# A change to a kernel

A Trainium2 kernel in raw Bass. Each change is traced through the code before it is run; then its result is given, and at the end why.

## The inputs

From the reference program:

~~~python
D_MODEL = 2048
BATCH = 1
SEQ = 256
DEPTH = 2
N_META = 16
BLOCK = 128
META_PAD = BLOCK - N_META
SB_HEADS = 8
SB_HEAD_DIM = 128
SB_W = SB_HEADS * SB_HEAD_DIM
MLA_HEADS = 8
Q_LORA = 512
KV_LORA = 256
NOPE_DIM = 128
ROPE_DIM = 64
V_DIM = 128
MLA_W = MLA_HEADS * V_DIM
ROPE_THETA = 10000.0
D_FF = 5632
CONV_W = 3
EPS = 1e-6
IN_WIDTHS = (SB_W, SB_W, SB_W, Q_LORA, KV_LORA, ROPE_DIM, D_MODEL, D_MODEL)
D_IN = SB_W * 3 + Q_LORA + KV_LORA + ROPE_DIM + 2 * D_MODEL
kernel_name = "hybrid_stickbreak_mla_convglu"
_drawn_inputs = setup_inputs
def setup_inputs(seed: int = 0) -> dict:
    key = jax.random.key(seed)
    ks = jax.random.split(key, 20)
    f32 = jnp.float32
    def nrm(k, shape, scale):
        return jax.random.normal(k, shape, f32) * scale
    def gain(k, shape):
        return 1.0 + 0.02 * jax.random.normal(k, shape, f32)
    return {
        "x": nrm(ks[0], (BATCH, SEQ, D_MODEL), 1.0),
        "meta_tokens": nrm(ks[1], (N_META, D_MODEL), 1.0),
        "norm_mix": gain(ks[2], (DEPTH, D_MODEL)),
        "w_in": nrm(ks[3], (DEPTH, D_MODEL, D_IN), D_MODEL ** -0.5),
        "q_norm": gain(ks[4], (DEPTH, Q_LORA)),
        "w_uq": nrm(ks[5], (DEPTH, Q_LORA, MLA_HEADS * (NOPE_DIM + ROPE_DIM)), Q_LORA ** -0.5),
        "kv_norm": gain(ks[6], (DEPTH, KV_LORA)),
        "w_ukv": nrm(ks[7], (DEPTH, KV_LORA, MLA_HEADS * (NOPE_DIM + V_DIM)), KV_LORA ** -0.5),
        "w_sb_out": nrm(ks[8], (DEPTH, SB_W, D_MODEL), SB_W ** -0.5),
        "w_mla_out": nrm(ks[9], (DEPTH, MLA_W, D_MODEL), MLA_W ** -0.5),
        "w_o": nrm(ks[10], (DEPTH, D_MODEL, D_MODEL), D_MODEL ** -0.5),
        "norm_ffn": gain(ks[11], (DEPTH, D_MODEL)),
        "w_up": nrm(ks[12], (DEPTH, D_MODEL, 2 * D_FF), D_MODEL ** -0.5),
        "conv_w": nrm(ks[13], (DEPTH, CONV_W, 2 * D_FF), CONV_W ** -0.5),
        "conv_b": nrm(ks[14], (DEPTH, 2 * D_FF), 0.02),
        "w_down": nrm(ks[15], (DEPTH, D_FF, D_MODEL), D_FF ** -0.5),
        "final_norm": gain(ks[16], (D_MODEL,)),
    }
def setup_inputs(seed=0):
    import zlib
    import numpy as np
    out = dict(_drawn_inputs(seed))
    spreads = {}
    factors = {'norm_mix': 4.095,
     'q_norm': 8.0,
     'kv_norm': 8.0,
     'norm_ffn': 2.799,
     'conv_b': 2.814,
     'final_norm': 2.895}
    for name, (base, spread) in spreads.items():
        noise = np.random.default_rng([zlib.crc32(name.encode()), seed]).standard_normal(out[name].shape)
        drawn = base * np.exp(spread * noise) if base else spread * noise
        out[name] = __import__('jax').numpy.asarray(drawn.astype(out[name].dtype))
    for name, factor in factors.items():
        out[name] = (out[name] * factor).astype(out[name].dtype)
    return out
~~~

## The kernel

This version passes the check below. Parts that the changes do not touch are left out, as marked.

~~~python
from contextlib import ExitStack
import numpy as np
import concourse.bass as bass
from concourse import mybir
F32 = mybir.dt.float32
F32R = mybir.dt.float32r
ALU = mybir.AluOpType
ACT = mybir.ActivationFunctionType
AX_X = mybir.AxisListType.X
P = 128
D_MODEL, SEQ, N_META, DEPTH = 2048, 256, 16, 2
HEADS, HEAD_DIM = 8, 128
# ... lines 13 to 15 left out
C = D_MODEL // P
CQ, CKV = Q_LORA // P, KV_LORA // P
FF = D_FF // P
PHASES = 2
FP = FF // PHASES
DK = FP // 2
# ... lines 22 to 24 left out
FULL, MINI, DOWN = (8, 8), (8, 4), (6, 5)
A_SLOTS = CQ + CKV + 1
B_SLOTS, B_UNITS = 4, 7
C_SLOTS, C_UNITS = 6, 8
# ... lines 29 to 40 left out
class Layer:
    def __init__(self, n):
# ... lines 43 to 47 left out
        slots = [A_SLOTS, B_SLOTS * HEADS, C_SLOTS * C // 2, C]
        units = [A_SLOTS, B_UNITS * HEADS, C_UNITS * C // 2, C]
        for _ in range(PHASES):
            slots += [2 * FP, 2 * C]
            units += [2 * FP, C]
        g = [n * sum(slots) + sum(slots[:i]) for i in range(len(slots) + 1)]
        u = [n * sum(units) + sum(units[:i]) for i in range(len(units) + 1)]
        self.slot_a, self.slot_b, self.slot_c, self.slot_d = g[:4]
        self.unit_a, self.unit_b, self.unit_c, self.unit_d = u[:4]
        self.slot_up, self.slot_down = g[4:8:2], g[5:8:2]
# ... lines 58 to 75 left out
def slot_sizes(g):
    for ly in LAYERS:
        if g < ly.slots:
            if ly.slot_b <= g < ly.slot_c and (g - ly.slot_b) % B_SLOTS == 3:
                return MINI
            if any(first <= g < first + 2 * C for first in ly.slot_down):
                return DOWN
            return FULL
def wait_above_zero(eng, sem, value):
    if not isinstance(value, int) or value > 0:
        eng.wait_ge(sem, value)
# ... lines 87 to 90 left out
def ahead(split, base, step, s, i):
    at = base + s + 2
    where = at + step * i
    sizes = slot_sizes(where) if isinstance(i, int) else slot_sizes(at + step)
    if sizes is None:
        return lambda e: None
    if isinstance(i, int):
        return lambda e: split(where, 0, 0, e, sizes)
    return lambda e: split(at, step, i, e, sizes)
def trunk(nc, xt, w_lat, w_qkv, w_mini, w_mix, w_out, w_up, w_down, vecs, consts, out):
    with ExitStack() as ctx:
        def sb(name, shape, dt):
            return ctx.enter_context(nc.sbuf_tensor(name, shape, dt))
        def sem(name):
            return ctx.enter_context(nc.semaphore(name))
        x = sb("x", [P, C, T], F32)
        xg_hi = sb("xg_hi", [P, C, T], F32R)
        xg_lo = sb("xg_lo", [P, C, T], F32R)
        act_r = sb("act_r", [P, 64, T], F32R)
        o_hi, o_lo = act_r[:, 0:16], act_r[:, 16:32]
        mg_hi, mg_lo = act_r[:, 32:48], act_r[:, 48:64]
        mid_hi, mid_lo = act_r[:, 0:FP], act_r[:, FP:2 * FP]
        lat_hi, lat_lo = act_r[:, 32:38], act_r[:, 38:44]
        q_hi, q_lo, k_hi, k_lo = (act_r[:, 44 + i] for i in range(4))
        qn_hi, qn_lo, kn_hi, kn_lo = (act_r[:, 48 + i] for i in range(4))
        qr_hi, qr_lo, kr_hi, kr_lo = (act_r[0:ROPE, 52 + i] for i in range(4))
        vflat = act_r[:, 56:64].rearrange("p a b -> p (a b)")
        sv_hi, sv_lo, mv_hi, mv_lo = (vflat[:, 384 * i:384 * (i + 1)] for i in range(4))
        prob_r = sb("prob_r", [P, 4 * SB_W], F32R)
        sp_hi, sp_lo, w_hi, w_lo = (prob_r[:, SB_W * i:SB_W * (i + 1)] for i in range(4))
        pa_hi, pa_lo = prob_r[0:16, 0:T], prob_r[0:16, T:2 * T]
        pb_hi, pb_lo = prob_r[:, 2 * T:2 * T + 384], prob_r[:, 2 * T + 384:2 * T + 768]
        raw = sb("raw", [P, 2, 16, P], F32)
        ws_hi = sb("ws_hi", [P, 4, 8, P], F32R)
        ws_lo = sb("ws_lo", [P, 4, 8, P], F32R)
        tmp = sb("tmp", [P, 7, T + 4], F32)
        ev = [tmp[:, 0, 0:T], tmp[:, 1, 0:T]]
        v_f, vm_f = tmp[:, 2, 0:T], tmp[:, 3, 0:T]
        rope_a, rope_b = tmp[0:ROPE, 4, 0:T], tmp[0:ROPE, 5, 0:T]
        att = sb("att", [P, 3 * SB_W], F32)
        sa, spf, prob = (att[:, SB_W * i:SB_W * (i + 1)] for i in range(3))
        con_f = att[:, 0:K_R]
        acc = sb("acc", [P, T], F32)
        acc_q, acc_kv = sa[:, 0:T], spf[:, 0:T]
        sq = sb("sq", [P, T], F32)
        ms = sb("ms", [P, T], F32)
        r_main = sb("r_main", [P, T], F32)
        r_q = sb("r_q", [P, T], F32)
        r_kv = sb("r_kv", [P, T], F32)
        rope_q = sb("rope_q", [P, T], F32)
        small = sb("small", [P, 12], F32)
        mx, nmx, sums, rs = (small[:, 3 * i:3 * i + 3] for i in range(4))
        vec = sb("vec", [P, V_FINAL + C], F32)
        con = sb("con", [P, P + P + T], F32)
        x_sq = tmp[:].rearrange("p a b -> p (a b)")[:, 0:4 * T].rearrange("p (k t) -> p k t", t=T)
        ident, ones, rope_t = con[:, 0:P], con[:, P:2 * P], con[:, 2 * P:2 * P + T]
        con_r = sb("con_r", [P, K_R], F32R)
        id_r, tri_r, none_r = con_r[:, 0:P], con_r[:, K_TRI:K_TRI + P], con_r[:, K_ONE:K_ONE + P]
        sbm_r, mlm_r = con_r[:, K_SBM:K_SBM + SB_W], con_r[:, K_MLM:K_MLM + MLA_W + 16]
        U0, U1, U2, SS, SM, PB, PV, VT = (
            ctx.enter_context(nc.psum_tensor(n, [P, 512], F32))
# ... lines 152 to 161 stand in the diff
        tile_hi = sem("tile_hi")
        tile_split = sem("tile_split")
        sq_done, sq_added = sem("sq_done"), sem("sq_added")
        ssq_summed, ms_ready, ln_done, r0_ready, newton, r_ready = (
            sem(n) for n in ("ssq_summed", "ms_ready", "ln_done", "r0_ready", "newton", "r_ready"))
        conr_ready, init_done = sem("conr_ready"), sem("init_done")
        lat_hi_done, lat_split = sem("lat_hi_done"), sem("lat_split")
        kr_parts, kr_f, kr_hi_done, kr_split = sem("kr_parts"), sem("kr_f"), sem("kr_hi_done"), sem("kr_split")
        ropeq_ready = sem("ropeq_ready")
        q_hi_done, q_split, k_hi_done, k_split = (sem(n) for n in ("q_hi_done", "q_split", "k_hi_done", "k_split"))
        qn_hi_done, qn_split, kn_hi_done, kn_split = (
            sem(n) for n in ("qn_hi_done", "qn_split", "kn_hi_done", "kn_split"))
        qr_f, qr_hi_done, qr_split = sem("qr_f"), sem("qr_hi_done"), sem("qr_split")
        sv_t, sv_hi_done, sv_split = sem("sv_t"), sem("sv_hi_done"), sem("sv_split")
        mv_t, mv_hi_done, mv_split = sem("mv_t"), sem("mv_hi_done"), sem("mv_split")
        sb_scores, sp_act, sp_f, sp_hi_done, sp_split = (
            sem(n) for n in ("sb_scores", "sp_act", "sp_f", "sp_hi_done", "sp_split"))
        sb_cum, w_f, w_hi_d, w_spl, sb_pv = (sem(n) for n in ("sb_cum", "w_f", "w_hi_d", "w_spl", "sb_pv"))
        mla_scores, mx_ready, nmx_ready, p_exp, rs_ready, p_norm, p_t = (
            sem(n) for n in ("mla_scores", "mx_ready", "nmx_ready", "p_exp", "rs_ready", "p_norm", "p_t"))
        p_hi_done, p_split, mla_pv = sem("p_hi_done"), sem("p_split"), sem("mla_pv")
        osb_hi, osb_split = sem("osb_hi"), sem("osb_split")
        om_hi, om_split = sem("om_hi"), sem("om_split")
        gate_ready = sem("gate_ready")
        mg_f, mg_hi_done, mg_split = sem("mg_f"), sem("mg_hi_done"), sem("mg_split")
        acc_zero = sem("acc_zero")
        cv0, cv1, cv2 = sem("conv_tap0"), sem("conv_tap1"), sem("conv_tap2")
        silu_done = sem("silu_done")
        mid_f, mid_hi_done, mid_split = sem("mid_f"), sem("mid_hi_done"), sem("mid_split")
        gain_done, y_ready, y_pool = sem("gain_done"), sem("y_ready"), sem("y_pool")
        def scale_part(eng, part):
            tiles = slice(4 * part, 4 * part + 4)
            r = r_main[:, N_META:T].rearrange("p (o t) -> p o t", o=1).to_broadcast([P, 4, SEQ])
            return eng.tensor_tensor(x[:, tiles, N_META:T], x[:, tiles, N_META:T], r, ALU.mult).then_inc(
                y_pool if part == 3 else y_ready, 1)
# ... lines 197 to 219 stand in the diff
            for ly in LAYERS:
# ... lines 221 to 244 stand in the diff
                sp.dma_start(out[:, tiles], x[:, tiles, N_META:T]).then_inc(stored, 16)
            sp.wait_ge(stored, 64)
        @block.tensor
        def _(pe):
            def mm3(dst, a, b, start, stop):
                pe.matmul(dst, a[0], b[0], start=start, stop=False, skip_group_check=True)
                pe.matmul(dst, a[0], b[1], start=False, stop=False, skip_group_check=True)
                return pe.matmul(dst, a[1], b[0], start=False, stop=stop, skip_group_check=True)
            def half(base, step, i, e):
                pe.wait_ge(w_split, 2 * base + e + 1 + 2 * step * i)
                return (2 * base + e) % 4
            def bank_free(base, step, i, back=2):
                wait_above_zero(pe, unit_evac, base + 1 - back + step * i)
            def weights(b, t):
                return ws_hi[:, b, t, :], ws_lo[:, b, t, :]
            def unit(ly, bank, slot, unit0, step, ustep, i, src, lo_col, first_wait=None, sizes=FULL, back=2):
                bank_free(unit0, ustep, i, back)
                k = 0
                for e in range(2):
                    b = half(slot, step, i, e)
                    for t in range(sizes[e]):
                        if first_wait:
                            first_wait(k)
                        last = mm3(bank[:, 0:T - lo_col], weights(b, t), (src[0][:, k, lo_col:T], src[1][:, k, lo_col:T]),
                                   start=k == 0, stop=k == sum(sizes) - 1)
                        k += 1
                    last.then_inc(w_used, 1)
            def ssq(norm, squares, lo_col, *parts):
# ... lines 273 to 279 left out
            def latents(ly):
                for s in range(A_SLOTS):
# ... lines 282 to 285 left out
                    unit(ly, A_BANKS[s], ly.slot_a + s, ly.unit_a + s, 0, 0, 0, (xg_hi, xg_lo),
                         ly.qs if s < CQ else 0, wait, back=2 if s < 2 else 3)
                    if s == (1 if ly.n == 0 else 0):
                        if ly.n == 0:
                            pe.wait_ge(ones_loaded, 16)
# ... lines 291 to 294 left out
            def project(ly, h, s):
                if s < 3:
                    unit(ly, U[s % 2], ly.slot_b + s, ly.unit_b + s, B_SLOTS, B_UNITS, h, (xg_hi, xg_lo),
# ... lines 298 to 300 left out
                for u, (bank, l0, nk, lo_col) in enumerate(((U1, 0, CQ, ly.qs), (U0, 0, CQ, ly.qs), (PB, CQ, CKV, 0), (U2, CQ, CKV, 0))):
# ... lines 302 to 307 left out
                    if u % 2 == 0:
                        b, t = half(ly.slot_b + 3, B_SLOTS, h, u // 2), 0
# ... lines 310 to 315 left out
            def sb_score(ly, h):
                tiles, width = ly.sb_tiles()
# ... lines 318 to 321 left out
                for k0, kn, q0, qn, col in tiles:
# ... lines 323 to 325 left out
            def turn(bank, src, tiles, done):
                for i, (k0, kn) in enumerate(tiles):
                    last = pe.transpose(bank[0:kn, P * i:P * i + P], src[:, k0:k0 + kn], ident)
# ... lines 329 to 337 left out
            def mla_score(ly, h):
# ... lines 339 to 342 left out
                t0 = M_T0 + (16 if ly.last else 0)
                pe.matmul(SM[:, 0:M_T0], id_r, mlm_r[:, 0:M_T0], start=True, stop=False, skip_group_check=True)
                pe.matmul(SM[:, M_T0:MLA_W], id_r, mlm_r[:, t0:t0 + 16], start=False, stop=False, skip_group_check=True)
# ... lines 346 to 351 left out
            def sb_cumsum(ly, h):
                tiles, _ = ly.sb_tiles()
                pe.wait_ge(sp_split, ly.head + h + 1)
                for a, (_, kn, q0, _, col) in enumerate(tiles):
                    for k0b, knb, q0b, qnb, colb in tiles[a:]:
# ... lines 357 to 370 left out
            def mla_turn(ly, h):
                pe.wait_ge(p_norm, 3 * (ly.head + h + 1))
                tiles = ly.mla_tiles()
                for b, (k, q) in enumerate(((1, 1), (1, 2), (2, 2))):
                    k0, col = MLA_TILES[k][0], tiles[q][3]
                    pe.transpose(PB[:, P * b:P * b + P], prob[:, col + k0:col + k0 + P], ident)
                for q0, qn, _, col in tiles:
# ... lines 378 to 389 left out
            def mix_pair(ly, i, between=(None, None, None)):
                slot, un = ly.slot_c, ly.unit_c
                for s in range(4):
                    unit(ly, U[s % 2], slot + s, un + s, C_SLOTS, C_UNITS, i, (xg_hi, xg_lo), ly.qs,
# ... lines 394 to 396 left out
                for s in range(4):
                    pe.wait_ge((osb_split, om_split)[s % 2], ly.head + HEADS)
                    bank_free(un + 4 + s, C_UNITS, i)
                    b = half(slot + 4 + s // 2, C_SLOTS, i, s % 2)
# ... lines 401 to 412 left out
            for ly in LAYERS:
# ... lines 414 to 439 left out
                with pe.Fori(0, C // 2) as i:
                    for s in range(2):
                        wait = (lambda k: pe.wait_ge(mg_split, C * ly.n + k + 1)) if s == 0 else None
                        unit(ly, U[s], ly.slot_d + s, ly.unit_d + s, 2, 2, i, (mg_hi, mg_lo), ly.qs, wait)
                for ph in range(PHASES):
                    def up_pair(j, with_ssq=False):
                        for s in range(2):
                            wait = (lambda k: pe.wait_ge(tile_split, ly.xs + k + 1)) if s == 0 else None
                            unit(ly, U[s], ly.slot_up[ph] + s, ly.unit_up[ph] + s, 2, 2, j, (xg_hi, xg_lo), ly.qs, wait)
                            if with_ssq and s == 0:
                                ssq(ly.norm + 3, ly.sq + CQ + CKV + C, ly.qs)
                    if ph == 0:
                        up_pair(0, True)
                        with pe.Fori(1, FP) as j:
                            up_pair(j)
                    else:
                        with pe.Fori(0, FP) as j:
                            up_pair(j)
                    with pe.Fori(0, C // 2) as i:
                        for s in range(2):
                            m = s
                            bank_free(ly.unit_down[ph] + m, 2, i)
                            k = 0
                            for half_n in range(4):
                                slot = ly.slot_down[ph] + 2 * m + half_n // 2
                                b = half(slot, 4, i, half_n % 2)
                                for t in range(DOWN[half_n % 2]):
                                    if s == 0:
                                        pe.wait_ge(mid_split, FF * ly.n + FP * ph + k + 1)
                                    last = mm3(U[m][:, 0:T - ly.fo], weights(b, t),
                                               (mid_hi[:, k, ly.fo:T], mid_lo[:, k, ly.fo:T]), k == 0, k == FP - 1)
                                    k += 1
                                last.then_inc(w_used, 1)
            ssq(4 * DEPTH, LAYERS[-1].sq + CQ + CKV + 2 * C, N_META)
        @block.scalar
# ... lines 475 to 481 stand in the diff
                act.activation(ws_hi[:, n % 4, 0:sizes[e]], raw[:, slot % 2, t0:t0 + sizes[e]],
                               ACT.Copy).then_inc(w_hi_done, 1)
            def hi(dst, src, ready, count, done):
                act.wait_ge(ready, count)
                act.activation(dst, src, ACT.Copy).then_inc(done, 1)
            def tile_gain(m, col, ready, count, lo_col):
                act.wait_ge(ready, count)
                act.activation(xg_hi[:, m, lo_col:T], x[:, m, lo_col:T], ACT.Copy,
                               scale=vec[:, bass.ds(m + col, 1)]).then_inc(tile_hi, 1)
            def inv_rms(norm, dst, lo_col):
                act.wait_ge(ms_ready, norm + 1)
                act.activation(dst[:, lo_col:T], ms[:, lo_col:T], ACT.Ln).then_inc(ln_done, 1)
                act.wait_ge(ln_done, norm + 1)
                act.activation(dst[:, lo_col:T], dst[:, lo_col:T], ACT.Exp, scale=-0.5).then_inc(r0_ready, 1)
            def before_q(ly, h):
                _, w = ly.sb_tiles()
                H = ly.head + h
                act.wait_ge(sb_scores, H + 1)
                act.activation(sa[:, 0:w], SS[:, 0:w], ACT.Abs).then_inc(sp_act, 1)
                act.wait_ge(sp_act, 3 * H + 1)
                act.activation(sa[:, 0:w], sa[:, 0:w], ACT.Exp, scale=-1.0).then_inc(sp_act, 1)
                act.wait_ge(sp_act, 3 * H + 2)
                act.activation(sa[:, 0:w], sa[:, 0:w], ACT.Ln, bias=1.0).then_inc(sp_act, 1)
                hi(sp_hi[:, 0:w], spf[:, 0:w], sp_f, H + 1, sp_hi_done)
                ahead(w_half, ly.slot_b, B_SLOTS, 3, h)(1)
            def after_q(ly, h, W):
                _, w = ly.sb_tiles()
                H = ly.head + h
                act.wait_ge(nmx_ready, H + 1)
                for i, (q0, qn, kn, col) in enumerate(ly.mla_tiles()):
                    last = act.activation(prob[0:qn, col:col + kn], SM[0:qn, col:col + kn], ACT.Exp,
                                          bias=nmx[0:qn, i:i + 1], accum_out=sums[0:qn, i:i + 1])
                last.then_inc(p_exp, 1)
# ... lines 515 to 519 left out
            def after_k(ly, h):
# ... lines 521 to 523 left out
                act.activation(pb_hi, PB[:, 0:384], ACT.Copy).then_inc(p_hi_done, 1)
            def after_v(ly, h):
                hi(o_hi[:, h + HEADS, ly.qs:T], PV[:, 0:T - ly.qs], mla_pv, ly.head + h + 1, om_hi)
            def project(ly, h, s, between=None):
                H = ly.head + h
                W = ahead(w_half, ly.slot_b, B_SLOTS, s, h)
# ... lines 530 to 541 left out
                    hi(qn_hi[:, ly.qs:T], ev[0][:, ly.qs:T], unit_evac, u + 4, qn_hi_done)
                    hi(qr_hi[:, ly.qs:T], rope_a[:, ly.qs:T], qr_f, H + 1, qr_hi_done)
                    W(0)
                    hi(sv_hi, VT[:, 0:384], sv_t, H + 1, sv_hi_done)
                    hi(kn_hi, ev[1], unit_evac, u + 6, kn_hi_done)
            def head(ly, h):
                before_q(ly, h - 1)
                project(ly, h, 0, after_q)
                project(ly, h, 1)
                after_k(ly, h - 1)
                project(ly, h, 2)
                after_v(ly, h - 1)
                project(ly, h, 3)
            def mix_pair(ly, i, tail=None):
                if tail is not None:
                    before_q(ly, tail)
                for s in range(C_SLOTS):
                    W = ahead(w_half, ly.slot_c, C_SLOTS, s, i)
                    W(0)
                    if tail is not None and s == 0:
                        after_q(ly, tail, W)
                    else:
                        W(1)
                    if s < 4:
                        act.wait_ge(unit_evac, ly.unit_c + s + 1 + C_UNITS * i)
                        act.activation(tmp[:, s, ly.qs:T], tmp[:, s, ly.qs:T], ACT.Sigmoid).then_inc(gate_ready, 1)
                    else:
                        hi(mg_hi[:, 2 * i + s - 4, ly.qs:T], tmp[:, 6, ly.qs:T], mg_f, C * ly.n + s - 3 + 2 * i, mg_hi_done)
# ... lines 570 to 577 stand in the diff
                    tile_gain(m, V_MIX, x_loaded[part], 16, 0)
                if part == 1:
                    w_half(0, 0, 0, 1, FULL)
            w_half(1, 0, 0, 0, FULL)
            act.activation(x_sq, x[:, 8:12], ACT.Square).then_inc(x_squared, 1)
            w_half(1, 0, 0, 1, FULL)
            act.wait_ge(x_summed, 1)
            act.activation(x_sq, x[:, 12:16], ACT.Square).then_inc(x_squared, 1)
            act.wait_ge(vec_rest, 16)
            act.wait_ge(conr_loaded, 16)
            act.activation(con_r[:], con_f, ACT.Copy).then_inc(conr_ready, 1)
            for ly in LAYERS:
                if ly.n:
                    act.preload_act_table_set("natural_log_exp_and_others")
                for s in range(A_SLOTS):
# ... lines 593 to 598 stand in the diff
                        act.wait_ge(unit_evac, ly.unit_a + s + 1)
                        act.activation(lat_hi[:, s, lo_col:T], ev[s % 2][:, lo_col:T], ACT.Copy,
# ... lines 601 to 607 stand in the diff
                project(ly, 0, 2)
                inv_rms(ly.norm + 2, r_kv, 0)
                project(ly, 0, 3)
                looped(act, 1, HEADS, lambda h: head(ly, h))
                mix_pair(ly, 0, HEADS - 1)
                looped(act, 1, C // 2, lambda i: mix_pair(ly, i))
                def residual(i, slot0, count, unit0, col):
                    for mm in range(2):
                        for s in range(count):
                            W = ahead(w_half, slot0 + count * mm, 2 * count, s, i)
                            W(0)
                            W(1)
                            if s == count - 1 and col == V_FINAL:
                                m = 2 * i + mm
                                act.wait_ge(sq_done, ly.sq + CQ + CKV + C + m + 1)
                                act.activation(x[:, m, N_META:T], x[:, m, N_META:T], ACT.Copy,
                                               scale=vec[:, bass.ds(m + col, 1)]).then_inc(gain_done, 1)
                            elif s == count - 1 and col is not None:
                                tile_gain(2 * i + mm, col, unit_evac, unit0 + mm + 1 + 2 * i, ly.qs)
                looped(act, 0, C // 2, lambda i: residual(i, ly.slot_d, 1, ly.unit_d, ly.vec + V_FFN))
                for ph in range(PHASES):
                    def mid(j):
                        hi(mid_hi[:, j, ly.fo:T], tmp[:, 6, ly.fo:T], mid_f, FF * ly.n + FP * ph + j + 1, mid_hi_done)
                    def up_pair(j, first=False):
                        pair = FF * ly.n + FP * ph + j
                        for s in range(2):
                            W = ahead(w_half, ly.slot_up[ph], 2, s, j)
                            W(0)
                            if s == 0 and not first:
                                mid(j - 1)
                            if first and ph == 0 and s == 0:
                                act.preload_act_table_set("natural_log_exp_and_others")
                                inv_rms(ly.norm + 3, r_main, ly.qs)
                            W(1)
                            cw = ly.vec + V_CONV + (2 * FP * ph + s) * (CONV_W + 1)
                            act.wait_ge(unit_evac, ly.unit_up[ph] + s + 1 + 2 * j)
                            act.activation(tmp[:, 2 + s, ly.fo:T], tmp[:, s, 0:T - ly.fo], ACT.Identity,
                                           bias=vec[:, bass.ds(cw + 3 + 8 * j, 1)],
                                           scale=vec[:, bass.ds(cw + 8 * j, 1)]).then_inc(cv0, 1)
                            if s == 0:
                                act.wait_ge(cv2, 2 * pair + 1)
                                act.activation(tmp[:, 4, ly.fo:T], tmp[:, 2, ly.fo:T], ACT.Silu).then_inc(silu_done, 1)
                    up_pair(0, True)
                    looped(act, 1, FP, up_pair)
                    mid(FP - 1)
                    col = None if ph < PHASES - 1 else V_FINAL if ly.last else LAYERS[ly.n + 1].vec + V_MIX
                    looped(act, 0, C // 2, lambda i: residual(i, ly.slot_down[ph], 2, ly.unit_down[ph], col))
            inv_rms(4 * DEPTH, r_main, N_META)
        @block.vector
        def _(dve):
            def w_half(slot, step, i, e, sizes):
                n = 2 * slot + e
                dve.wait_ge(w_hi_done, n + 1 + 2 * step * i)
                t0 = sizes[0] * e
                dve.tensor_tensor(ws_lo[:, n % 4, 0:sizes[e]], raw[:, slot % 2, t0:t0 + sizes[e]],
                                  ws_hi[:, n % 4, 0:sizes[e]].bitcast(F32), ALU.subtract).then_inc(w_split, 1)
            def lo(dst, src, part, ready, count, done):
                dve.wait_ge(ready, count)
                dve.tensor_tensor(dst, src, part.bitcast(F32), ALU.subtract).then_inc(done, 1)
            def lo_gain(dst, src, gain, part, ready, count, done):
                dve.wait_ge(ready, count)
                dve.scalar_tensor_tensor(out=dst, in0=src, scalar=gain, in1=part.bitcast(F32),
                                         op0=ALU.mult, op1=ALU.subtract).then_inc(done, 1)
            def tile_lo(m, col, count, lo_col):
                lo_gain(xg_lo[:, m, lo_col:T], x[:, m, lo_col:T], vec[:, bass.ds(m + col, 1)],
                        xg_hi[:, m, lo_col:T], tile_hi, count, tile_split)
            def inv_rms(norm, dst, features, lo_col):
                v, r, t = ms[:, lo_col:T], dst[:, lo_col:T], tmp[:, 6, lo_col:T]
                dve.wait_ge(ssq_summed, norm + 1)
                dve.tensor_scalar(v, U2[:, 0:T - lo_col], 1.0 / features, EPS, ALU.mult, ALU.add).then_inc(ms_ready, 1)
                dve.wait_ge(r0_ready, norm + 1)
                dve.tensor_tensor(t, r, r, ALU.mult).then_inc(newton, 1)
                dve.wait_ge(newton, 3 * norm + 1)
                dve.tensor_tensor(t, t, v, ALU.mult).then_inc(newton, 1)
                dve.wait_ge(newton, 3 * norm + 2)
                dve.tensor_scalar(t, t, -0.5, 1.5, ALU.mult, ALU.add).then_inc(newton, 1)
                dve.wait_ge(newton, 3 * norm + 3)
                dve.tensor_tensor(r, r, t, ALU.mult).then_inc(r_ready, 1)
                dve.wait_ge(r_ready, norm + 1)
            def leave(dst, bank, factor, used, lo_col, scale=None):
                dve.wait_ge(w_used, used)
                src, r = bank[:, 0:T - lo_col], factor[:, lo_col:T]
                if scale is None:
                    dve.tensor_tensor(dst, src, r, ALU.mult).then_inc(unit_evac, 1)
                else:
                    dve.scalar_tensor_tensor(out=dst, in0=src, scalar=scale, in1=r,
                                             op0=ALU.mult, op1=ALU.mult).then_inc(unit_evac, 1)
            def before_q(ly, h):
# ... lines 696 to 701 left out
                ahead(w_half, ly.slot_b, B_SLOTS, 3, h)(1)
# ... lines 703 to 726 left out
            def project(ly, h, s, between=None):
                H, qs = ly.head + h, ly.qs
                W = ahead(w_half, ly.slot_b, B_SLOTS, s, h)
                used = 2 * (ly.slot_b + s) + 2 * B_SLOTS * h
# ... lines 731 to 768 left out
            def mix_pair(ly, i, tail=None):
                qs, tiles = ly.qs, C * ly.n + 2 * i
                if tail is not None:
                    before_q(ly, tail)
                for s in range(C_SLOTS):
                    W = ahead(w_half, ly.slot_c, C_SLOTS, s, i)
                    used = 2 * (ly.slot_c + s) + 2 * C_SLOTS * i
# ... lines 776 to 783 left out
                    else:
                        dve.wait_ge(gate_ready, 2 * (tiles + m) + 2)
# ... lines 786 to 788 left out
                        dve.wait_ge(unit_evac, ly.unit_c + 6 + 2 * m + C_UNITS * i)
                        dve.tensor_tensor(tmp[:, 6, qs:T], tmp[:, 4, qs:T], tmp[:, 5, qs:T], ALU.add).then_inc(mg_f, 1)
                        W(1)
                        lo(mg_lo[:, 2 * i + m, qs:T], tmp[:, 6, qs:T], mg_hi[:, 2 * i + m, qs:T],
                           mg_hi_done, tiles + m + 1, mg_split)
                    if tail is not None and s in (1, 2):
                        (after_k, after_v)[s - 1](ly, tail)
            dve.memset(small[:], 1.0)
            dve.memset(VT[:], 0.0).then_inc(init_done, 1)
            w_half(0, 0, 0, 0, FULL)
            dve.wait_ge(vec_head, 16)
            for part in range(4):
                dve.wait_ge(x_loaded[part], 16)
                for m in range(4 * part, 4 * part + 4):
                    tile_lo(m, V_MIX, m + 1, 0)
                if part == 1:
                    w_half(0, 0, 0, 1, FULL)
            w_half(1, 0, 0, 0, FULL)
            for e in range(2):
                dve.wait_ge(x_squared, e + 1)
                dve.tensor_reduce((ms, r_q)[e][:], x_sq.rearrange("p k t -> p t k"), AX_X, ALU.add).then_inc(x_summed, 1)
                if e == 0:
                    w_half(1, 0, 0, 1, FULL)
            dve.wait_ge(vec_rest, 16)
            dve.wait_ge(con_loaded, 16)
            for ly in LAYERS:
                qs = ly.qs
                for s in range(A_SLOTS):
                    W = ahead(w_half, ly.slot_a, 0, s, 0)
# ... lines 818 to 823 stand in the diff
                        if s >= 2:
                            dve.wait_ge(sq_done, ly.sq + s - 1)
                        leave(ev[s % 2][:, c:T], A_BANKS[s], r_main, used, c)
                        g = ly.vec + V_Q + s
                        lo_gain(lat_lo[:, s, c:T], ev[s % 2][:, c:T], vec[:, g:g + 1], lat_hi[:, s, c:T],
                                lat_hi_done, (CQ + CKV) * ly.n + s + 1, lat_split)
                    else:
                        dve.wait_ge(w_used, used)
                        dve.tensor_tensor(rope_a, U2[0:ROPE, 0:T], rope_t[0:ROPE], ALU.mult)
                        dve.tensor_tensor(rope_b, U2[ROPE:P, 0:T], rope_t[ROPE:P], ALU.mult).then_inc(unit_evac, 1)
                        dve.wait_ge(unit_evac, ly.unit_a + A_SLOTS)
                        dve.tensor_tensor(rope_a, rope_a, rope_b, ALU.add).then_inc(kr_parts, 1)
# ... lines 836 to 842 stand in the diff
                inv_rms(ly.norm + 1, r_q, Q_LORA, qs)
                dve.scalar_tensor_tensor(out=rope_q[:, qs:T], in0=rope_t[:, qs:T], scalar=MLA_SCALE, in1=r_q[:, qs:T],
                                         op0=ALU.mult, op1=ALU.mult).then_inc(ropeq_ready, 1)
                project(ly, 0, 2)
                inv_rms(ly.norm + 2, r_kv, KV_LORA, 0)
                dve.wait_ge(ropeq_ready, ly.n + 1)
                project(ly, 0, 3)
                looped(dve, 1, HEADS, lambda h: head(ly, h))
                mix_pair(ly, 0, HEADS - 1)
                looped(dve, 1, C // 2, lambda i: mix_pair(ly, i))
                def residual(i, slot0, count, unit0, lo_col, col, tiles):
                    for mm in range(2):
                        for s in range(count):
                            W = ahead(w_half, slot0 + count * mm, 2 * count, s, i)
                            W(0)
                            if s == count - 1:
                                m = 2 * i + mm
                                dve.wait_ge(w_used, 2 * (slot0 + count * (mm + 1)) + 4 * count * i)
                                dve.tensor_tensor(x[:, m, lo_col:T], U[mm][:, 0:T - lo_col], x[:, m, lo_col:T],
                                                  ALU.add).then_inc(unit_evac, 1)
                            W(1)
                            if s == count - 1 and col is not None:
                                tile_lo(m, col, tiles + m + 1, ly.qs)
                looped(dve, 0, C // 2, lambda i: residual(i, ly.slot_d, 1, ly.unit_d, qs, ly.vec + V_FFN, ly.xs))
                if ly.fo == 0:
                    dve.memset(tmp[:, 0:2, 0:CONV_W - 1], 0.0)
                c0 = qs - ly.fo + CONV_W - 1
                for ph in range(PHASES):
                    fo, n = ly.fo, T - ly.fo
                    def mid(j):
                        lo(mid_lo[:, j, fo:T], tmp[:, 6, fo:T], mid_hi[:, j, fo:T], mid_hi_done,
                           FF * ly.n + FP * ph + j + 1, mid_split)
                    def up_pair(j, first=False):
                        pair = FF * ly.n + FP * ph + j
                        for s in range(2):
                            W = ahead(w_half, ly.slot_up[ph], 2, s, j)
# ... lines 879 to 881 left out
                            if first and ph == 0 and s == 0:
                                inv_rms(ly.norm + 3, r_main, D_MODEL, qs)
                            leave(tmp[:, s, c0:c0 + T - qs], U[s], r_main, 2 * (ly.slot_up[ph] + s) + 2 + 4 * j, qs)
                            W(1)
                            cw = ly.vec + V_CONV + (2 * FP * ph + s) * (CONV_W + 1)
# ... lines 887 to 897 left out
                    col = LAYERS[ly.n + 1].vec + V_MIX if ph == PHASES - 1 and not ly.last else None
                    looped(dve, 0, C // 2, lambda i: residual(i, ly.slot_down[ph], 2, ly.unit_down[ph], ly.fo, col, ly.xs + C))
# ... lines 900 to 904 left out
        def _(pool):
# ... lines 906 to 909 left out
            def square(acc, src, count, lo_col, ready, ready_count):
                pool.wait_ge(ready, ready_count)
                pool.tensor_tensor(sq[:, lo_col:T], src, src, ALU.mult).then_inc(sq_done, 1)
# ... lines 913 to 961 left out
def kernel(x, meta_tokens, norm_mix, w_in, q_norm, w_uq, kv_norm, w_ukv, w_sb_out, w_mla_out, w_o,
           norm_ffn, w_up, conv_w, conv_b, w_down, final_norm):
    import concourse.bacc as bacc
    from concourse.bass_utils import run_bass_kernel_spmd
    (x, meta_tokens, norm_mix, w_in, q_norm, w_uq, kv_norm, w_ukv, w_sb_out, w_mla_out, w_o, norm_ffn, w_up,
     conv_w, conv_b, w_down, final_norm) = (np.asarray(a) for a in (
         x, meta_tokens, norm_mix, w_in, q_norm, w_uq, kv_norm, w_ukv, w_sb_out, w_mla_out, w_o, norm_ffn, w_up,
         conv_w, conv_b, w_down, final_norm))
# ... lines 970 to 975 left out
    def tiles(w, starts):
        return np.stack([_packed(w, s + ar(P)) for s in starts], 1)
    uq, ukv = ROPE + HEAD_DIM, 2 * HEAD_DIM
    arrays = {
        "xt": np.concatenate([meta_tokens, x[0]], 0).T.reshape(C, P, T).swapaxes(0, 1),
        "w_lat": np.concatenate([tiles(w_in, [c_q + P * i for i in range(CQ)] + [c_kv + P * i for i in range(CKV)]),
                                 _packed(w_in, k_rope + turned)[:, None]], 1),
        "w_qkv": np.stack([tiles(w_in, [width * s + P * h for s in range(3)]) for h in range(HEADS)], 1),
        "w_mini": np.stack([np.concatenate([
            _packed(w_uq, uq * h + ar(P)), _packed(w_uq, uq * h + P + turned),
            _packed(w_ukv, ukv * h + ar(P)), _packed(w_ukv, ukv * h + P + ar(P))], -2) for h in range(HEADS)], 1),
        "w_mix": np.stack([np.stack([
# ... lines 988 to 990 left out
        "w_out": tiles(w_o, [P * m for m in range(C)]),
        "w_upp": np.stack([tiles(w_up, [P * j, D_FF + P * j]) for j in range(FF)], 1),
        "w_dn": tiles(w_down, [P * m for m in range(C)]),
        "consts": _constants(),
    }
    arrays["w_mix"] = arrays["w_mix"].reshape(DEPTH, C // 2, C_SLOTS, P, 16, P)[:, :, [0, 1, 3, 4, 2, 5]]
    arrays["w_out"] = arrays["w_out"].reshape(DEPTH, C // 2, 2, P, 16, P)
    arrays["w_upp"] = arrays["w_upp"].reshape(DEPTH, PHASES, FP, 2, P, 16, P)
    arrays["w_dn"] = arrays["w_dn"].reshape(DEPTH, C, P, PHASES, 2, DK, P).transpose(0, 3, 1, 4, 2, 5, 6)
# ... lines 1000 to 1011 left out
    order = ["xt", "w_lat", "w_qkv", "w_mini", "w_mix", "w_out", "w_upp", "w_dn", "vecs", "consts"]
# ... lines 1013 to 1017 left out
~~~

## The check

Each version is built for the chip and then run in the instruction-level simulator with its race detector on. The run must end, and the outputs must be finite and agree with the reference within bounds. A version can fail by a data race, a semaphore race, a deadlock, NaN or inf, wrong values, a read of memory that it has not written, or a refusal by the build. The simulator fills memory that was never written with NaN and refuses most reads of bytes that still belong to an earlier tile.

## Change 1, to the kernel above

~~~diff
--- before.py
+++ after.py
@@ -152,10 +152,10 @@
             for n in ("U0", "U1", "U2", "SS", "SM", "PB", "PV", "VT"))
         U = [U0, U1]
         A_BANKS = [U0, U1, PB, U0, U1, PB, U2]
-        raw_full = [sem("raw_full0"), sem("raw_full1")]
+        raw_full = [sem(f"raw_full{i}") for i in range(4)]
         x_loaded = [sem(f"x_loaded{i}") for i in range(4)]
-        first_half, vec_head, vec_rest, ones_loaded, con_loaded, conr_loaded, stored = (
-            sem(n) for n in ("first_half", "vec_head", "vec_rest", "ones_loaded", "con_loaded", "conr_loaded", "stored"))
+        vec_head, vec_rest, ones_loaded, con_loaded, conr_loaded, stored = (
+            sem(n) for n in ("vec_head", "vec_rest", "ones_loaded", "con_loaded", "conr_loaded", "stored"))
         x_squared, x_summed = sem("x_squared"), sem("x_summed")
         w_hi_done, w_split, w_used = sem("w_hi_done"), sem("w_split"), sem("w_used")
         unit_evac = sem("unit_evac")
@@ -197,23 +197,27 @@
         block = ctx.enter_context(nc.Block())
         @block.sync
         def _(sp):
-            def load(base, step, i, src, tiles):
-                if base >= 2:
-                    sp.wait_ge(w_split, 2 * base - 2 + 2 * step * i)
-                dst = raw[:, base % 2, 0:tiles, :]
-                sp.dma_start(dst, src).then_inc(raw_full[base % 2], 16)
+            def load_half(base, step, i, e, src, sizes):
+                n = 2 * base + e
+                if n >= 4:
+                    sp.wait_ge(w_split, n - 3 + 2 * step * i)
+                tiles = slice(sizes[0] * e, sizes[0] * e + sizes[e])
+                sp.dma_start(raw[:, base % 2, tiles, :], src[:, tiles, :]).then_inc(raw_full[n % 4], 16)
+            def load(base, step, i, src, sizes=FULL):
+                for e in range(2):
+                    load_half(base, step, i, e, src, sizes)
             def load_x(part):
                 tiles = slice(4 * part, 4 * part + 4)
                 sp.dma_start(x[:, tiles], xt[:, tiles]).then_inc(x_loaded[part], 16)
-            sp.dma_start(raw[:, 0, 0:8], w_lat[0, 0, :, 0:8]).then_inc(first_half, 16)
+            load_half(0, 0, 0, 0, w_lat[0, 0], FULL)
             sp.dma_start(vec[:, 0:V_CONV], vecs[:, 0:V_CONV]).then_inc(vec_head, 16)
             load_x(0)
             load_x(1)
-            sp.dma_start(raw[:, 0, 8:16], w_lat[0, 0, :, 8:16]).then_inc(raw_full[0], 16)
+            load_half(0, 0, 0, 1, w_lat[0, 0], FULL)
             load_x(2)
             load_x(3)
             sp.dma_start(con[:, 0:2 * P], consts[:, K_POS - P:K_ROPE]).then_inc(ones_loaded, 16)
-            load(1, 0, 0, w_lat[0, 1], 16)
+            load(1, 0, 0, w_lat[0, 1])
             sp.dma_start(con[:, 2 * P:], consts[:, K_ROPE:K_ALL]).then_inc(con_loaded, 16)
             sp.dma_start(con_f, consts[:, 0:K_R]).then_inc(conr_loaded, 16)
             sp.dma_start(vec[:, V_CONV:V_FINAL + C], vecs[:, V_CONV:V_FINAL + C]).then_inc(vec_rest, 16)
@@ -221,24 +225,24 @@
                 n = ly.n
                 for s in range(A_SLOTS):
                     if ly.slot_a + s >= 2:
-                        load(ly.slot_a + s, 0, 0, w_lat[n, s], 16)
+                        load(ly.slot_a + s, 0, 0, w_lat[n, s])
                 with sp.Fori(0, HEADS) as h:
                     for s in range(3):
-                        load(ly.slot_b + s, B_SLOTS, h, w_qkv[n, h, s], 16)
-                    load(ly.slot_b + 3, B_SLOTS, h, w_mini[n, h], sum(MINI))
+                        load(ly.slot_b + s, B_SLOTS, h, w_qkv[n, h, s])
+                    load(ly.slot_b + 3, B_SLOTS, h, w_mini[n, h], MINI)
                 with sp.Fori(0, C // 2) as i:
                     for s in range(C_SLOTS):
-                        load(ly.slot_c + s, C_SLOTS, i, w_mix[n, i, s], 16)
+                        load(ly.slot_c + s, C_SLOTS, i, w_mix[n, i, s])
                 with sp.Fori(0, C // 2) as i:
                     for s in range(2):
-                        load(ly.slot_d + s, 2, i, w_out[n, i, s], 16)
+                        load(ly.slot_d + s, 2, i, w_out[n, i, s])
                 for ph in range(PHASES):
                     with sp.Fori(0, FP) as j:
                         for s in range(2):
-                            load(ly.slot_up[ph] + s, 2, j, w_up[n, ph, j, s], 16)
+                            load(ly.slot_up[ph] + s, 2, j, w_up[n, ph, j, s])
                     with sp.Fori(0, C) as m:
                         for s in range(2):
-                            load(ly.slot_down[ph] + s, 2, m, w_down[n, ph, m, s], DK)
+                            load(ly.slot_down[ph] + s, 2, m, w_down[n, ph, m, s], DOWN)
             for part in range(4):
                 tiles = slice(4 * part, 4 * part + 4)
                 sp.wait_ge(y_ready if part < 3 else y_pool, part + 1 if part < 3 else 1)
@@ -475,7 +479,7 @@
         def _(act):
             def w_half(slot, step, i, e, sizes):
                 n = 2 * slot + e
-                act.wait_ge(raw_full[slot % 2], 16 * (slot // 2 + 1) + 8 * step * i)
+                act.wait_ge(raw_full[n % 4], 16 * (n // 4 + 1) + 8 * step * i)
                 if n >= 4:
                     act.wait_ge(w_used, n - 3 + 2 * step * i)
                 t0 = sizes[0] * e
@@ -570,8 +574,7 @@
                     if tail is not None and s in (1, 2):
                         (after_k, after_v)[s - 1](ly, tail)
             act.preload_act_table_set("natural_log_exp_and_others")
-            act.wait_ge(first_half, 16)
-            act.activation(ws_hi[:, 0], raw[:, 0, 0:8], ACT.Copy).then_inc(w_hi_done, 1)
+            w_half(0, 0, 0, 0, FULL)
             act.wait_ge(vec_head, 16)
             for part in range(4):
                 for m in range(4 * part, 4 * part + 4):
@@ -593,6 +596,7 @@
                     W = ahead(w_half, ly.slot_a, 0, s, 0)
                     W(0)
                     if s == 0:
+                        W(1)
                         inv_rms(ly.norm, r_main, 0)
                     if s < A_SLOTS - 1:
                         lo_col = ly.qs if s < CQ else 0
@@ -601,7 +605,8 @@
                                        scale=vec[:, ly.vec + V_Q + s:ly.vec + V_Q + s + 1]).then_inc(lat_hi_done, 1)
                     else:
                         hi(kr_hi, rope_a, kr_f, ly.n + 1, kr_hi_done)
-                    W(1)
+                    if s:
+                        W(1)
                 project(ly, 0, 0)
                 project(ly, 0, 1)
                 inv_rms(ly.norm + 1, r_q, ly.qs)
@@ -818,6 +823,7 @@
                     used = 2 * (ly.slot_a + s) + 2
                     W(0)
                     if s == 0:
+                        W(1)
                         inv_rms(ly.norm, r_main, D_MODEL, 0)
                     if s < A_SLOTS - 1:
                         c = qs if s < CQ else 0
@@ -836,7 +842,8 @@
                         dve.wait_ge(kr_parts, ly.n + 1)
                         dve.tensor_tensor(rope_a, rope_a, r_main[0:ROPE], ALU.mult).then_inc(kr_f, 1)
                         lo(kr_lo, rope_a, kr_hi, kr_hi_done, ly.n + 1, kr_split)
-                    W(1)
+                    if s:
+                        W(1)
                 dve.wait_ge(sq_done, ly.sq + CQ + CKV)
                 project(ly, 0, 0)
                 project(ly, 0, 1)
~~~

### Trace

1. The diff, hunk by hunk.
   - Semaphores: `raw_full` grows from 2 to 4, and `first_half` goes.
   - Sync loads: `load_half` issues one DMA per half into `raw[:, base % 2, tiles]`, waits `w_split >= n - 3 + 2*step*i` and increments `raw_full[n % 4]`. The preamble loads of slots 0 and 1 go through it.
   - Sync loops: tile counts become size pairs (FULL by default, MINI, DOWN).
   - Scalar `w_half`: it waits on `raw_full[n % 4]` at `16*(n//4+1) + 8*step*i`.
   - Scalar preamble: the hand-written first half becomes `w_half(0,0,0,0,FULL)`.
   - Scalar and vector latent loops: at `s == 0`, `W(1)` moves ahead of `inv_rms`.

2. Semaphore names and counts. Half n = 2*base+e increments `raw_full[n % 4]` by 16, and a loop trip advances n by 2*step, which is step/2 DMAs per semaphore, or 8*step.
   - Steps in the loops are 4, 6, 2, 2, and for down 2 on sync against 4 on scalar (one `i` there covers two `m`), all even.
   - Half 0 waits raw_full[0] >= 16, half 5 waits raw_full[1] >= 32, and half 358 waits raw_full[2] >= 16*90 = 1440, where n = 2, 6, ..., 358 is the 90th DMA. The counts agree.
   - `first_half` has no printed reader left: both its increment and its wait are removed together.

3. Can two in-flight DMAs share one semaphore? The Trainium skill's DMA page warns that early engine completions of a second DMA can then fill the first one's count. The DMA of half n is issued only after `w_split >= n-3`, which means halves 0 to n-4 are split. The split of n-4 followed `w_hi_done`, and that followed the full count of half n-4's DMA. One DMA per semaphore is in flight, so this closes.

4. Preamble. Halves 0 to 3 have n < 4 and no wait. Sync issues half 0, vec, x, half 1, x, ones, then halves 2 and 3. Scalar's `w_half(0,0,0,0,FULL)` waits raw_full[0] >= 16, skips `w_used`, and writes `ws_hi[:, 0, 0:8]` from `raw[:, 0, 0:8]`: the bytes and increment of the removed lines. The shapes are legal as before.

5. Does the moved `W(1)` deadlock? In layer 0 at s = 0 it is half 5: sync needs w_split >= 2, scalar needs w_used >= 2.
   - That use is by PE's unit for slot 0, half 1, whose halves are split in the preamble and which needs no `r_main`.
   - PE reaches `ssq` after unit 1 in layer 0 and after unit 0 in layer 1, both at or after that use. Halves 2 and 3 for unit 1 are also split in the preamble.
   - Vector runs its own `W(1)` at the same point, waiting on `w_hi_done`, which scalar gives before its `inv_rms`.
   - Order of halves on both engines stays 4, 5, 6, so the plain counters `w_hi_done` and `w_split` keep their meaning. No cycle appears.

6. Does the weaker wait protect `raw`? Formerly a load waited `2*base - 2`, both halves of slot base-2. Now half e of slot base waits only through half e of slot base-2. That suffices exactly where the new half's tiles lie inside what is already split. The regions are:
   - FULL: 0:8 and 8:16.
   - MINI: 0:8 and 8:12.
   - DOWN: 0:6 and 6:11.

7. FULL to FULL: half 0 rewrites 0:8, split; half 1 rewrites 8:16, split. FULL to MINI and back: the boundary is 8 on both sides, so the same holds. DOWN to DOWN: 0:6 over 0:6, 6:11 over 6:11. FULL to DOWN: half 0 writes 0:6 inside 0:8; half 1 writes 6:11, spanning both old halves, but its wait covers both. All these close.

8. DOWN to FULL remains: half 0 writes 0:8 over a slot whose half 0 held only 0:6. Does anything cover tiles 6 and 7?
   - Layer 0 slots: A 7, B 32, C 48, D 16, up 2*22 = 44, down 32, up 44, down 32. So `slot_a` 0, `slot_b` 7, `slot_c` 39, `slot_d` 87, `slot_up[0]` 103, `slot_down[0]` 147, `slot_up[1]` 179.
   - At slot 179, e = 0: n = 358, buffer 179 % 2 = 1, tiles 0:8, wait `w_split >= 355`. That covers halves 0 to 354.
   - Half 354 is slot 177, e = 0, tiles 0:6 of buffer 1. Half 355 is slot 177, e = 1, tiles 6:11 of the same buffer, and its split is the 356th increment.
   - So the DMA of half 358 may write tiles 6 and 7 while scalar's Copy and vector's subtract for half 355 still have to read them.

9. Could an earlier wait on sync cover it? The preceding sync instruction is half 357, which waits w_split >= 354, weaker still. No other sync wait stands between the down loop and the next up loop. Vector increments `w_split` for half 354 and only later, after `w_hi_done >= 356`, executes the read for half 355, so that read is always after the release point. The write of half 355's own DMA is on raw_full[3], which sync never waits on; that makes a write against a write as well, since the skill says DMAs through the same engine are not ordered without a completion semaphore.

10. How often it is met. The same edge occurs for slot 180: n = 360 waits 357, while half 357 (slot 178, tiles 6:11) is the 358th split. It recurs at layer 0's second down phase into layer 1's slots 255 and 256, and in layer 1's phase change. `slot_sizes` gives DOWN for slots 147 to 178, so the reader really uses 6:11, matching `t0 = sizes[0] * e`.

11. Weighing. The semaphore counts, preamble and moved `W(1)` close. The DOWN-to-FULL crossing leaves a DMA write of raw tiles 6:8 unordered against two engine reads and an earlier DMA write, on every schedule. Wrong values would depend on timing, whereas the missing order is certain, so the race detector is expected to stop the version first with a data race on `raw`.

Verdict before the run: it fails with a data race (chance of passing: 4 in 100).

### Result

The version failed with a data race.

~~~text
RaceCondition: Single-core race (core 0)
WRITE(raw) without proper synchronization with prior op READ(raw) which is Activation instruction #702, but this WRITE is only synchronized with Activation instructions through #701. The current op is SDMA packets on HWDGE queue of SP (qSPDynamicHW) engines 0,1,2,3,4,5,6,7,8,9,10,11,12,13,14,15 (#367 on engine 0).
Prior Instruction I-7017 : ACT Activation wait:S[w_used]>=352 out=[dt.float32r@ws_hi_set+3072:[[4096, 128], [1, 640]]] in=[dt.float32@raw_set+2816:[[4096, 128], [1, 640]], 0, 1, 0] func=ActivationFunctionType.Copy  update:S[w_hi_done]++1
Current Instruction I-402 :  SP DMACopy out=[dt.float32@raw_set+2048:[[4096, 128], [1, 1024]], R64[SP_bcreg0_lo:SP_bcreg0_hi]] in=[dt.float32@in_w_upp_set:R[SP_tmp_400][[2048, 128], [1, 1024]], R64[SP_bcreg0_lo:SP_bcreg0_hi]] queue=qSPDynamicHW mode=Copy oob_is_err=True cce_op=AluOpType.bypass single_packet=False ant_dge_precooked=True  update:S[raw_full2]+=16
~~~

## Why change 1 failed

Another version passed the same check. Against the failing version (the hunks that bear on the fault; 2 others are left out):

~~~diff
--- before.py
+++ after.py
@@ -120,7 +120,7 @@
         sp_hi, sp_lo, w_hi, w_lo = (prob_r[:, SB_W * i:SB_W * (i + 1)] for i in range(4))
         pa_hi, pa_lo = prob_r[0:16, 0:T], prob_r[0:16, T:2 * T]
         pb_hi, pb_lo = prob_r[:, 2 * T:2 * T + 384], prob_r[:, 2 * T + 384:2 * T + 768]
-        raw = sb("raw", [P, 2, 16, P], F32)
+        raw = sb("raw", [P, 4, 8, P], F32)
         ws_hi = sb("ws_hi", [P, 4, 8, P], F32R)
         ws_lo = sb("ws_lo", [P, 4, 8, P], F32R)
         tmp = sb("tmp", [P, 7, T + 4], F32)
@@ -202,7 +202,7 @@
                 if n >= 4:
                     sp.wait_ge(w_split, n - 3 + 2 * step * i)
                 tiles = slice(sizes[0] * e, sizes[0] * e + sizes[e])
-                sp.dma_start(raw[:, base % 2, tiles, :], src[:, tiles, :]).then_inc(raw_full[n % 4], 16)
+                sp.dma_start(raw[:, n % 4, 0:sizes[e], :], src[:, tiles, :]).then_inc(raw_full[n % 4], 16)
             def load(base, step, i, src, sizes=FULL):
                 for e in range(2):
                     load_half(base, step, i, e, src, sizes)
@@ -482,9 +482,7 @@
                 act.wait_ge(raw_full[n % 4], 16 * (n // 4 + 1) + 8 * step * i)
                 if n >= 4:
                     act.wait_ge(w_used, n - 3 + 2 * step * i)
-                t0 = sizes[0] * e
-                act.activation(ws_hi[:, n % 4, 0:sizes[e]], raw[:, slot % 2, t0:t0 + sizes[e]],
-                               ACT.Copy).then_inc(w_hi_done, 1)
+                act.activation(ws_hi[:, n % 4, 0:sizes[e]], raw[:, n % 4, 0:sizes[e]], ACT.Copy).then_inc(w_hi_done, 1)
             def hi(dst, src, ready, count, done):
                 act.wait_ge(ready, count)
                 act.activation(dst, src, ACT.Copy).then_inc(done, 1)
@@ -663,8 +661,7 @@
             def w_half(slot, step, i, e, sizes):
                 n = 2 * slot + e
                 dve.wait_ge(w_hi_done, n + 1 + 2 * step * i)
-                t0 = sizes[0] * e
-                dve.tensor_tensor(ws_lo[:, n % 4, 0:sizes[e]], raw[:, slot % 2, t0:t0 + sizes[e]],
+                dve.tensor_tensor(ws_lo[:, n % 4, 0:sizes[e]], raw[:, n % 4, 0:sizes[e]],
                                   ws_hi[:, n % 4, 0:sizes[e]].bitcast(F32), ALU.subtract).then_inc(w_split, 1)
             def lo(dst, src, part, ready, count, done):
                 dve.wait_ge(ready, count)
~~~

The change replaced `sp.wait_ge(w_split, 2 * base - 2 + 2 * step * i)` with a per-half `n - 3 + 2 * step * i`, but still put both halves in the slot's one buffer, `raw[:, base % 2, tiles, :]`, split at `sizes[0] * e`. The half boundary is tile 8 for FULL and tile 6 for DOWN, so half e of the old slot need not cover half e of the new one.

In the message, the prior read starts at raw+2816 = 2048 + 6*128 and has 640 elements: buffer 1, tiles 6 to 10. Its `w_used>=352` equals n - 3, so n = 355, the second half of slot 177. The current write starts at raw+2048 with 1024 elements, tiles 0 to 7, and increments `raw_full2`: half 358, the first of slot 179. It waits for `w_split` 355, which covers halves 0 to 354 only, so tiles 6 and 7 are unordered.

The old wait at slot 179 was 356, both halves of slot 177.

The repair gives each half its own region: `raw = sb("raw", [P, 4, 8, P], F32)`, indexed `n % 4` in the DMA, the ACT copy and the DVE subtract. Half 358 then replaces half 354, exactly what 355 covers. This cures it.

The Trainium skill's overview says engines synchronize only through semaphores and unsynced access is a real hazard. A chip could therefore read overwritten weights, depending on timing (not run).

The trace in hindsight. The forecast was right. Step 8 decided it: half 358, wait 355, and tiles 6 and 7 of half 355 match the message's pair exactly. 

The result confirms step 8's ACT read. The DVE read and the DMA write against half 355's own DMA in step 9, and the further crossings in step 10, follow from the printed waits but are not named by the message. The passing version has none of them, since each half has its own region.

The closures in steps 3 to 5 were not contradicted by this failure, and the printed hunks of the passing version keep those counts; they do not show the moved `W(1)`. Step 5 partly rests on left-out lines of `latents`.

To carry over. When a buffer's reuse wait is narrowed from whole slots to parts, check each part's byte range against every part that last held those bytes, above all where consecutive phases split the slot at different points.
